# Hybrid trunk: gated convolution, chunked recurrence, MLPs and windowed attention

A Trainium2 kernel in raw Bass, and a series of changes to it. Each change is traced through the code, then its result is given.

The kernel runs a token mixer with a convolution half and a recurrent half, an MLP, sliding-window attention with sinks and a second MLP over 1024 tokens, keeping the residual `X` in SBUF. Dense products split each fp32 operand into a high and a low float32r part: weights go through `WR`, `WH` and `WL` in two slots, activations through `Hh` and `Hl` or, in the second product of an MLP, through `ACh` and `ACl`, and three matmuls per chunk and column half accumulate in PSUM. The recurrence runs in passes `n` from -1 to `NT`; each pass prepares chunk `n + 1`, inverts the triangular blocks of chunk `n` and applies state and output norm for chunk `n - 1`. Each compute engine has its own `body_*` function, and the `Track` objects turn named steps into semaphore counts that the other engines wait for. Many tiles share bytes at fixed offsets, so these waits also guard the reuse of memory between stages.

## The inputs

The reference program's inputs, by name, type and shape:

~~~text
x: float32 [1, 1024, 1024]
norm_mix: float32 [2, 1024]
norm_mlp: float32 [2, 1024]
mlp_up: float32 [2, 1024, 4096]
mlp_down: float32 [2, 4096, 1024]
w_in_ab: float32 [1, 1024, 3328]
conv_w: float32 [1, 3, 512]
shift_mu: float32 [1, 1792]
w0: float32 [1, 512]
w_decay2: float32 [1, 64, 512]
a0: float32 [1, 512]
w_aaa2: float32 [1, 64, 512]
w_gate2: float32 [1, 128, 512]
k_k: float32 [1, 512]
k_a: float32 [1, 512]
r_k: float32 [1, 8, 64]
lnx_w: float32 [1, 512]
lnx_b: float32 [1, 512]
w_out_ab: float32 [1, 1024, 1024]
w_qkv: float32 [1, 1024, 1280]
q_gain: float32 [1, 64]
k_gain: float32 [1, 64]
sinks: float32 [1, 16]
w_o: float32 [1, 1024, 1024]
~~~

## The kernel

This version passes the check below. Parts that the changes do not touch are left out, as marked.

~~~python
from contextlib import ExitStack
import numpy as np
import concourse.bass as bass
from concourse import mybir
from concourse.alu_op_type import AluOpType as ALU
ACT = mybir.ActivationFunctionType
AXX = mybir.AxisListType.X
F32 = mybir.dt.float32
F32R = mybir.dt.float32r
P = 128
D = 1024
S = 1024
KD = D // P
HALF = 512
NT = S // P
RH = 64
NP_ = 4
KAPPA = 0.6065306597126334
EPS = 1e-6
LNX_EPS = 64e-5
LEVELS = 6
MASKED = 4
NQ, NKV = 16, 2
WIN = 192
GF = 4
NG = 4096 // P // GF
C_ID, C_BLK, C_ONE, C_MU, C_MX, C_M0, C_RST, C_DIST = 0, 128, 256, 384, 640, 1408, 1536, 2048
C_I32 = C_M0 + 32
C_END = C_DIST + 2 * WIN
V_MIX, V_MLP, V_MU, V_W0, V_A0, V_KK, V_KA, V_RK, V_LW, V_LB, V_CW, V_QG, V_KG = (
    0, 16, 32, 46, 50, 54, 58, 62, 66, 70, 74, 86, 87)
V_ROWS = 88
V_QS = 88
STAGE = {"in": (0, 0), "out": (26, 26), "mlp0": (34, 34), "qkv": (98, 130), "wo": (108, 140),
         "mlp1": (116, 148)}
A_END = 148 + 96
N_EARLY = 15
N_LATE = 5
H_FILL = {"in": 0, "out": 1, "mlp0": 2, "qkv": 3, "wo": 4, "mlp1": 5}
# ... lines 40 to 64 left out
def hybrid_trunk(nc, x, norm_mix, norm_mlp, mlp_up, mlp_down, w_in_ab, conv_w, shift_mu, w0,
                 w_decay2, a0, w_aaa2, w_gate2, k_k, k_a, r_k, lnx_w, lnx_b, w_out_ab, w_qkv,
                 q_gain, k_gain, sinks, w_o, consts, out):
    ya_dram = nc.dram_tensor("ya_spill", (4, P, S), F32).ap()
    base = 16512
    def at(name, shape, kb, dt=F32):
        return nc.alloc_sbuf_tensor_at(name, [P] + shape, dt, offset=base + int(kb * 1024))
    X = at("residual", [KD, S], 0)
    Hh = at("h_hi", [KD, S], 32, F32R)
    Hl = at("h_lo", [KD, S], 64, F32R)
    WR = at("w_raw", [2, 1024], 96)
    WH = at("w_hi", [2, 1024], 104, F32R)
    WL = at("w_lo", [2, 1024], 112, F32R)
    ACh = at("mlp_hi", [GF, S], 120, F32R)
    ACl = at("mlp_lo", [GF, S], 136, F32R)
    RKV = at("rkv", [12, S], 120)
    WA = at("decay_aaa_in", [S], 168)
    GL = at("gate_in", [S], 172)
# ... lines 83 to 85 left out
    CON = at("constants", [C_END], 189)
    LOR = at("lora_w", [3, 4 * P], 197)
    VT = at("vectors", [96], 203)
    SNK = at("sink_cols", [NQ], 203.375)
    NSNK = at("minus_sinks", [NQ], 203.4375)
    T6 = at("prep_t6", [4, P], 203.5)
    GS = at("decay_ends", [2, 2, 4], 205.5)
    GSR = at("decay_ends_raw", [2, 4], 205.625)
    T7 = at("prep_t7", [4, P], 205.75)
    NR = at("key_norms", [2 * NP_], 188.84375)
    VR = at("group_norms", [2 * NP_], 188.875)
    RI = at("rms_inverse", [S], 203.5)
    SSQ = at("sum_squares", [NT], 188.625)
    RIV = at("rms_inverse_tokens", [2 * NT], 188.6875)
    XIN = at("x_in_tile", [4, KD, P], 120)
    VROW = at("vector_rows", [P], 136)
    T0, T1, T2, T3, T4, T5 = (at(f"prep_t{n}", [4, P], 32 + 2 * n) for n in range(6))
    TIC = at("diag_inv", [8, 32], 44)
    TTC = at("diag_inv_t", [8, 32], 45)
    YLC = at("diag_y", [8, 32], 46)
    MTC = at("diag_mt", [8, 32], 47)
    TOK = at("token_major", [3, 4 * P], 48)
    MTRB = at("mt_rb", [8, 2, P], 56)
    ARBK = at("a_r_b_k_dec", [2, 4, 4, P], 64)
    XLC = at("diag_x", [MASKED, 8, 32], 176)
    NTRK = at("nt_rk", [8, 2, P], 80)
    TIT = at("tri_inv_t", [8, P], 88)
    ZZ = at("z_part", [4 * P], 92)
    UU = at("u_part", [4 * P], 94)
    Y5 = at("half_y", [8, RH], 108)
    TI5 = at("half_inv", [8, RH], 110)
    SQO = at("head_squares", [4, P], 116)
    BON = at("bonus", [2, 4, P], 180)
    SP_ = at("state_in", [4, P], 186)
    GG = at("decay_to_next", [4], 188)
    Q = at("q_then_o", [KD, S], 120)
    K2 = at("k_zero_padded", [NKV, 2, S + RH], 152)
    VP = at("v_padded", [S + 2 * RH], 169.5)
    QR = at("head_roots", [2 * NT], 188.75)
    SQ = at("squares", [S], 198.5)
    QST = at("q_tile", [2, KD, P], 32)
    VST = at("v_window", [2, 2, P], 43)
    VTOK = at("v_token_major", [9, P], 190.5)
    PP = at("probs", [2, NQ, WIN], 50)
    PTA = at("probs_t_a", [NQ, P], 74)
    PTB = at("probs_t_b", [NQ, P], 82)
    STA = at("softmax_stats", [2, 6, NQ], 90)
    with ExitStack() as ctx:
        PS = ctx.enter_context(nc.psum_tensor("ps", [P, 8, HALF], F32))
        def sem(name):
            return ctx.enter_context(nc.semaphore(name))
# ... lines 137 to 149 left out
        def waited(engine, name):
            engine.sem_inc(seq[name], 1)
# ... lines 152 to 154 left out
        def vb(row, n=4, m=P):
            return VT[:, row:row + n].unsqueeze(2).to_broadcast([P, n, m])
        def over(ap, n):
            return ap.unsqueeze(1).to_broadcast([P, n, ap.shape[1]])
        def acc(a_slot, half=None):
            return (PS[:, 2 * a_slot:2 * a_slot + 2, :] if half is None
                    else PS[:, 2 * a_slot + half, :])
        def acc2(a_slot):
            return acc(a_slot).rearrange("p b n -> p (b n)")
# ... lines 164 to 169 left out
        def load_unit(sp, slot, u, src, k=8):
            sp.wait_ge(w_lo, u + 1)
            sp.dma_start(WR[:, slot].rearrange("p (k n) -> p k n", k=k), src).then_inc(w_load[slot], 16)
        def split_hi(act, slot, n, need):
            act.wait_ge(w_load[slot], 16 * n + 16)
            act.wait_ge(acc_done, need)
            nc.scalar.copy(WH[:, slot], WR[:, slot]).then_inc(w_hi, 1)
        def split_lo(dve, slot, u):
            dve.wait_ge(w_hi, u + 1)
            nc.vector.tensor_tensor(WL[:, slot], WR[:, slot], WH[:, slot].bitcast(F32),
                                    ALU.subtract).then_inc(w_lo, 1)
        def load_stage(sp, name, src, units):
            u0, _ = STAGE[name]
            with sp.Fori(0, units // 2) as i:
                for j in range(2):
                    load_unit(sp, j, u0 + 2 * i + j, src[:, :, bass.ds((2 * i + j) * P, P)])
        def load_mlp(sp, l):
            u0, _ = STAGE[f"mlp{l}"]
            with sp.Fori(0, NG) as g:
                for j in range(4):
                    load_unit(sp, j % 2, u0 + 8 * g + j, wup[l][:, :, bass.ds(g * 512 + j * P, P)])
                for d in range(4):
                    src = wdn[l][bass.ds(g, 1)].rearrange("a p k n -> p (a k) n")
                    load_unit(sp, d % 2, u0 + 8 * g + 4 + d, src[:, :, 256 * d:256 * d + 256], k=4)
        def product(t, slot, a_slot, a_half, u, nk, step, off, xh, xl, ready=None, new_unit=True, between=None):
            if new_unit:
                t.wait_ge(w_lo, u + 3)
            t.wait_ge(acc_free[a_slot], a_half + 1)
            for k in range(nk):
                if between and k in between:
                    between[k]()
                if ready is not None:
                    t.wait_ge(ready[0], ready[1] + k + 1)
                w_h = WH[:, slot, k * step + off:k * step + off + P]
                w_l = WL[:, slot, k * step + off:k * step + off + P]
                for ww, xx in ((w_h, xh), (w_h, xl), (w_l, xh)):
                    first, last = k == 0 and ww is w_h and xx is xh, k == nk - 1 and ww is w_l
                    for half in range(2):
                        m = nc.tensor.matmul(acc(a_slot, half), ww,
                                             xx[:, k, half * HALF:(half + 1) * HALF],
                                             start=first, stop=last)
            m.then_inc(acc_done, 1)
        def dense_pe(t, name, units):
            u0, a0_ = STAGE[name]
            fill = H_FILL[name]
            with t.Fori(0, units // 2) as i:
                for j in range(2):
                    product(t, j, j, a0_ // 2 + i, u0 + 2 * i + j, 8, P, 0, Hh, Hl,
                            ready=(h_lo, 8 * fill) if j == 0 else None)
        act_lo = sem("mlp_lo_done")
        out_tr, out_st, out_dma = sem("out_transposed"), sem("out_staged"), [sem("out_dma0"), sem("out_dma1")]
        def out_transposes(t, k):
            chunk_done(t, "end", k)
            t.wait_ge(out_st, k + 1)
            for tile in range(NT):
                m = nc.tensor.transpose(bank(4 + 2 * (k % 2) + tile // 4)[:, tile % 4],
                                        X[:, k, tile * P:tile * P + P], ident)
            m.then_inc(out_tr, 1)
        acc_banks67 = PS[:, 6:8, :].rearrange("p b n -> p (b n)")
        def mlp_pe(t, l):
            u0, a0_ = STAGE[f"mlp{l}"]
            def first_pair(g, after):
                t.wait_ge(w_lo, u0 + 8 * g + 4 + 3)
                t.wait_ge(acc_free[0], a0_ // 2 + 6 * g + 3)
                for n, (m, k) in enumerate(((0, 0), (0, 1), (0, 2), (1, 0), (1, 1), (0, 3), (1, 2), (1, 3))):
                    if n < 3 or k == 3:
                        t.wait_ge(act_lo, 4 * NG * l + 4 * g + 2 + k)
                    if n == 3:
                        t.wait_ge(acc_free[1], a0_ // 2 + 6 * g + 3)
                    if after and (m, k) == (1, 3):
                        after(t, 0)
# ... lines 241 to 247 left out
                    if k == 3:
                        i.then_inc(acc_done, 1)
            def group(g, between, after=None):
                for j in range(4):
# ... lines 252 to 269 left out
        NORMS = {"in": 0, "mlp0": 1, "qkv": 2, "mlp1": 3}
        def chunk_done(engine, name, k):
            a_next = STAGE[name][1] if name in STAGE else A_END
            engine.wait_ge(acc_free[k % 2], (a_next - 8 + k) // 2 + 2)
        def residual_done(engine, name):
            chunk_done(engine, name, KD - 1)
        def norm_pool(pool, name):
            base = 13 * (NORMS[name] - 1)
            TT = nc.gpsimd.tensor_tensor
            for k in range(KD - 1):
                chunk_done(pool, name, k)
                if k:
                    pool.wait_ge(sq_pool, base + 2 * k - 1)
                TT((ST1 if k else ST2)[:, 0:S], X[:, k], X[:, k], ALU.mult).then_inc(sq_pool, 1)
                if k:
                    pool.wait_ge(sq_pool, base + 2 * k)
                    TT(ST2[:, 0:S], ST2[:, 0:S], ST1[:, 0:S], ALU.add).then_inc(sq_pool, 1)
        def norm_act(act, name, row):
            n, f = NORMS[name], H_FILL[name]
            act.wait_ge(acc_done, STAGE[name][1] + 2)
            for k in range(KD):
                chunk_done(act, name, k)
                nc.scalar.activation(Hh[:, k], X[:, k], ACT.Copy, scale=VT[:, row + k:row + k + 1]).then_inc(h_hi, 1)
                if k == 0:
                    chunk_done(act, name, KD - 1)
# ... lines 295 to 299 left out
        def rms_root(act, sums):
            nc.scalar.activation(RIV[:, 0:NT], sums, ACT.Sqrt, bias=VT[:, 90:91], scale=1.0 / D).then_inc(rms_done, 1)
        def rms_spread(act, n):
            act.wait_ge(rinv_tr, n + 1)
            nc.scalar.copy(RI[:, :], PS[:, 4:6, :].rearrange("p b n -> p (b n)")).then_inc(ri_done, 1)
        def rms_invert(dve, n):
            dve.wait_ge(rms_done, n + 1)
            nc.vector.reciprocal(RIV[:, 0:NT], RIV[:, 0:NT]).then_inc(rinv_done, 1)
# ... lines 308 to 322 left out
            def sums():
                t.wait_ge(ss_add, n)
                for tile in range(NT):
                    m = nc.tensor.matmul(PS[:, 4, tile:tile + 1], ST2[:, tile * P:tile * P + P], ones[:, 0:1],
                                         start=True, stop=True)
                m.then_inc(ss_tok, 1)
            def spread():
                t.wait_ge(rinv_done, n + 1)
                for tile in range(NT):
                    m = nc.tensor.transpose(bank(4 + tile // 4)[:, tile % 4],
                                            RIV[:, tile:tile + 1].to_broadcast([P, P]), ident)
                m.then_inc(rinv_tr, 1)
            return {5: spread} if name == "in" else {2: sums, 5: spread}
        def bank(n):
            return PS[:, n, :].rearrange("p (a m) -> p a m", m=P)
        def scale_out(dve, dst, slot):
            nc.vector.tensor_tensor(dst, acc2(slot), RI[:, :], ALU.mult).then_inc(acc_free[slot], 1)
        def h_lo_split(dve, f, k, src, pos=None):
            pos = k if pos is None else pos
            dve.wait_ge(h_hi, 8 * f + pos + 1)
            nc.vector.tensor_tensor(Hl[:, k], src, Hh[:, k].bitcast(F32), ALU.subtract).then_inc(h_lo, 1)
# ... lines 344 to 359 left out
        def out_copy(act, k):
            j = k % 2
            act.wait_ge(out_tr, k + 1)
            act.wait_ge(out_dma[j], 16 * (k // 2) + 16)
            nc.scalar.copy(OT[:, j].rearrange("p t n -> p (t n)"),
                           PS[:, 4 + 2 * j:6 + 2 * j, :].rearrange("p b n -> p (b n)")).then_inc(out_st, 1)
# ... lines 366 to 383 left out
        def residual_act(act, name, units):
            u0, a0_ = STAGE[name]
            with act.Fori(0, units // 2) as i:
                for j in range(2):
                    split_hi(act, 1 - j, u0 // 2 + i + j, a0_ + 2 * i + j + 2)
# ... lines 389 to 401 left out
            def splits(first, end):
                with act.Fori(first, end) as i:
                    for j in range(2):
                        split_hi(act, 1 - j, i + j, 2 * i + j + 2)
# ... lines 406 to 411 left out
        def in_dve(dve):
            dve.wait_ge(h_lo, NT)
            nc.vector.memset(ST2[:, 0:2], 0.0).then_inc(conv_zero, 1)
            dve.wait_ge(conv_zero, 1)
            dve.wait_ge(ri_done, 1)
            with dve.Fori(0, 2) as i:
                for q in range(2):
                    for r in range(3):
                        j = 3 * q + r
                        split_lo(dve, (j + 1) % 2, 6 * i + j + 1)
                        dve.wait_ge(acc_done, 6 * i + j + 3)
                        dve.wait_ge(conv_done, 2 * i + q + 1)
                        scale_out(dve, (ST0[:, 0:S], ST1[:, 0:S], WA[:, 0:S])[r], j % 2)
                    g = 2 * i + q
                    w = VT[:, bass.ds(V_CW + g, 1)], VT[:, bass.ds(V_CW + 4 + g, 1)], \
                        VT[:, bass.ds(V_CW + 8 + g, 1)]
                    dve.wait_ge(acc_free[q], 3 * i + q + 3)
                    cu = ST2
                    nc.vector.tensor_tensor(cu[:, 2:S + 2], ST1[:, 0:S], WA[:, :], ALU.mult).then_inc(conv_step, 1)
# ... lines 431 to 448 left out
            def rkv_shift(i, j):
                shift(dve, 2 * i + (2 + j), 2 * i + j, j, i + 7, RKV[:, bass.ds(2 * i + j, 1), :])
# ... lines 451 to 455 left out
            for j in range(2):
                rkv_shift(5, j)
        def shift(dve, n, m, slot, half, dst):
            st = (ST0, ST1)[slot]
            dve.wait_ge(acc_done, 2 * half + (slot + 3))
            dve.wait_ge(shift_done, n + 1)
            scale_out(dve, st[:, 1:S + 1], slot)
            dve.wait_ge(acc_free[slot], half + 2)
            nc.vector.tensor_tensor(dst, st[:, 0:S].unsqueeze(1), st[:, 1:S + 1].unsqueeze(1), ALU.subtract)\
                .then_inc(shift_diff, 1)
# ... lines 466 to 470 left out
            def __init__(self, name, steps):
                self.sem, self.steps, self.next = sem(name), steps, 0
            def done(self, instruction, step):
                assert self.steps[self.next] == step, (self.steps[self.next], step)
                self.next = (self.next + 1) % len(self.steps)
                instruction.then_inc(self.sem, 1)
            def wait(self, engine, chunk, step):
                engine.wait_ge(self.sem, len(self.steps) * chunk + (self.steps.index(step) + 1))
# ... lines 479 to 481 left out
        prep_act = Track("prep_act", ["sq", "sw", "a", "nrm", "spread", "e1x", "e1", "e2", "g"])
        prep_dve = Track("prep_dve", ["kkr", "zws", "zas", "scan", "mid", "max", "end", "rcp", "d", "dx", "ka", "k2", "kkn",
                                      "a_dec", "k_dec", "b0", "r_dec", "b_dec", "bon"])
        lev_pe = Track("levels_pe", ["diag", "y0", "dt0", "y1", "dt1", "y2", "dt2", "y3", "dt3"])
        lev_act = Track("levels_act", ["y0", "y1", "y2", "y3"])
        lev_dve = Track("levels_dve", ["mtc", "i", "x0", "tt", "ti", "i0", "tt0", "i1", "tt1", "i2", "tt2", "i3", "tt3"])
        lev_pool = Track("levels_pool", ["x"])
        inv_pe = Track("inverse_pe", ["p1_0", "p1_1", "p2_0", "p2_1", "tok1", "tok3", "y4", "tok2", "dtt4", "dt4", "z",
                                      "y5", "dtt5"])
        inv_act = Track("inverse_act", ["tok1", "tok3", "half", "y4", "full", "tok2", "z", "y5"])
        inv_dve = Track("inverse_dve", ["m0", "m1", "n0", "n1", "t4", "tt4_0", "tt4_1", "tt5"])
        st_pe = Track("state_pe", ["u", "o"])
        sums_pe = Track("state_sums_pe", ["s"])
        st_act = Track("state_act", ["o"])
        st_dve = Track("state_dve", ["u", "s1_0", "s1_1", "s2_0", "s2_1"])
        next_dve = Track("next_decay_dve", ["gg"])
        out_pe = Track("out_pe", ["mean", "var", "vt", "gate"])
        out_act = Track("out_act", ["sq", "sd", "spread"])
        out_dve = Track("out_dve", ["d", "rcp", "m1", "m4", "yb"])
        out_pool = Track("out_pool", ["m2"])
        state_zero, blocks_zero = sem("state_zero"), sem("inverse_blocks_zero")
        B_T, B_Y, B_M, B_Z, B_H, B_PREP, B_OUT = 0, 1, (2, 3), 4, 5, 6, 7
        A_, R_, B_, K_ = 0, 1, 2, 3
        TOK_SLOT = {"tok1": (0, B_M[0]), "tok2": (1, B_M[0]), "tok3": (2, B_M[1])}
        def at_start(tile, n):
            return isinstance(tile, int) and tile < n
        def part(c, first):
            return RKV[:, first:first + 4, c * P:c * P + P]
        def quarter(i):
            return slice(32 * i, 32 * i + 32)
        def half_rows(i):
            return slice(RH * i, RH * i + RH)
        def block_bank(n, w):
            return PS[:, n, :].rearrange("p (h m) -> p h m", m=w)
        def by_parity(ap):
            return ap.rearrange("p (j g) m -> p g j m", g=2)
        def diag_const(col, heads=8):
            return over(CON[:, col:col + 32], heads)
        def by_head(ap, cols):
            return (ap.rearrange("p a (g m) -> p (a g) m", m=RH), cols.unsqueeze(2).to_broadcast([P, 2 * NP_, RH]))
        def state_blocks(par):
            return SP_[half_rows(par), :, half_rows(par)]
        def body_pe(t, n):
# ... lines 525 to 527 left out
            MM, TR = nc.tensor.matmul, nc.tensor.transpose
            def diag_products(bank_n, left, right):
                for h in range(8):
                    for q in range(4):
                        m = MM(block_bank(bank_n, 32)[quarter(q), h], left[quarter(q), h], right[quarter(q), h],
                               start=True, stop=True)
                return m
            def level_y(k):
                if k:
                    lev_dve.wait(t, n, f"i{k - 1}")
                    lev_pool.wait(t, n, "x")
                else:
                    lev_dve.wait(t, n, "ti")
                lev_pe.done(diag_products(B_Y, XLC[:, k], TIC), f"y{k}")
            def level_dt(k):
                lev_act.wait(t, n, f"y{k}")
                if k:
                    lev_dve.wait(t, n, f"tt{k - 1}")
                lev_pe.done(diag_products(B_T, TTC, YLC), f"dt{k}")
            def row_products(q, b):
# ... lines 548 to 554 left out
            def to_tokens(name):
                for p in range(4):
                    src = {"tok1": ARBK[:, s, B_, p], "tok2": ARBK[:, s, K_, p],
                           "tok3": RKV[:, 8 + p, n * P:n * P + P]}[name]
                    m = TR(bank(TOK_SLOT[name][1])[:, p], src, ident)
                inv_pe.done(m, name)
            top, low = half_rows(0), half_rows(1)
            if inv:
                prep_dve.wait(t, n, "b_dec")
                if state:
                    lev_dve.wait(t, c, "tt3")
                    lev_act.wait(t, c, "y3")
                for p in range(4):
# ... lines 568 to 665 left out
            if inv:
                lev_dve.wait(t, n, "i3")
                if prep:
                    prep_dve.wait(t, e, "zas")
# ... lines 670 to 678 left out
                for p in range(4):
                    MM(bank(B_Z)[:, p], ARBK[:, s, A_, p], SP_[:, p], start=(p == 0), stop=False, skip_group_check=True)
                inv_act.wait(t, n, "tok1")
                to_tokens("tok2")
                inv_act.wait(t, n, "y4")
                lev_dve.wait(t, n, "tt3")
                for b in two:
                    q0, q1 = quarter(2 * b), quarter(2 * b + 1)
# ... lines 687 to 693 left out
            if prep:
                prep_dve.wait(t, e, "kkn")
                prep_pool.wait(t, e, "rk2")
                prep_pe.done(MM(bank(B_PREP), blk, T7[:, :], start=True, stop=True), "bon")
            if inv:
                inv_act.wait(t, n, "tok3")
                for h in range(8):
                    m = MM(PS[:, B_Z, RH * h:RH * h + RH], NTRK[:, h, 0], TOK[:, 2, RH * h:RH * h + RH],
                           start=False, stop=True, skip_group_check=True)
                inv_pe.done(m, "z")
                inv_act.wait(t, n, "half")
                inv_dve.wait(t, n, "tt4_1")
                for h in range(8):
                    m = MM(block_bank(B_H, RH)[low, h], MTRB[top, h, 0, low], TI5[top, h], start=True, stop=True)
                inv_pe.done(m, "y5")
            if state:
                out_dve.wait(t, c, "m1")
                for p in range(4):
                    m = MM(bank(B_OUT)[:, p], LOR[:, 2, p * P:(p + 1) * P], GL[:, c * P:c * P + P],
                           start=True, stop=True)
                out_pe.done(m, "gate")
            if inv:
                inv_act.wait(t, n, "y5")
                for h in range(8):
                    m = MM(block_bank(B_H, RH)[top, h], Y5[low, h], TIT[low, h, low], start=True, stop=True)
                inv_pe.done(m, "dtt5")
        def body_act(act, n):
            inv, state, prep = 0 <= n < NT, n > 0, n + 1 < NT
            c, e = n - 1, n + 1
            A = nc.scalar.activation
            def level_y(k):
                lev_pe.wait(act, n, f"y{k}")
                lev_act.done(nc.scalar.copy(YLC[:, :], block_bank(B_Y, 32)[:, 0:8]), f"y{k}")
            def tokens(name):
                slot, bank_n = TOK_SLOT[name]
                inv_pe.wait(act, n, name)
                inv_act.done(nc.scalar.copy(TOK[:, slot], PS[:, bank_n]), name)
            if prep:
                prep_dve.wait(act, e, "kkr")
                prep_act.done(A(T6[:, :], T5[:, :], ACT.Square), "sq")
            if state:
                st_pe.wait(act, c, "o")
                waited(act, "act")
                st_act.done(nc.scalar.copy(part(c, 4), bank(B_OUT)), "o")
# ... lines 738 to 764 left out
            if n == NT:
                mixed_act(act, 2)
            if inv:
                tokens("tok1")
                level_y(3)
            if state:
                out_dve.wait(act, c, "rcp")
                dst, src = by_head(SQO[:, :], VR[:, :])
                out_act.done(nc.scalar.copy(dst, src), "spread")
            if n == NT:
                mixed_act(act, 3)
            if inv:
                tokens("tok3")
                lev_dve.wait(act, n, "i3")
                nc.scalar.copy(TI5[quarter(0), :, 0:32], TIC[quarter(0)])
                inv_act.done(nc.scalar.copy(TI5[quarter(1), :, 32:RH], TIC[quarter(1)]), "half")
                inv_pe.wait(act, n, "y4")
                inv_act.done(nc.scalar.copy(YLC[:, :], block_bank(B_H, 32)[:, 0:8]), "y4")
            if prep:
                prep_dve.wait(act, e, "dx")
                prep_act.done(A(T4[:, :], T4[:, :], ACT.Exp, scale=-KAPPA), "e1x")
                prep_act.done(A(T2[:, :], T3[:, :], ACT.Exp, scale=-KAPPA), "e1")
                prep_act.wait(act, e, "e1")
                prep_act.done(A(T3[:, :], T3[:, :], ACT.Exp, scale=KAPPA), "e2")
            if inv:
                lev_dve.wait(act, n, "tt3")
                if state:
                    st_pe.wait(act, c, "u")
                for q in range(4):
                    m = nc.scalar.copy(TIT[quarter(q), :, quarter(q)], TTC[quarter(q)])
                inv_act.done(m, "full")
                tokens("tok2")
            if prep:
                prep_dve.wait(act, e, "end")
                prep_act.done(A(GS[:, e % 2], GSR[:, :], ACT.Exp, scale=-KAPPA), "g")
            if inv:
                inv_pe.wait(act, n, "z")
                inv_act.done(nc.scalar.copy(ZZ[:, :], PS[:, B_Z]), "z")
                inv_pe.wait(act, n, "y5")
                inv_act.done(nc.scalar.copy(Y5[RH:P], block_bank(B_H, RH)[RH:P]), "y5")
        def body_dve(dve, n):
            inv, state, prep = 0 <= n < NT, n > 0, n + 1 < NT
            c, e = n - 1, n + 1
            V, L, W = prep_dve, lev_dve, inv_dve
            TT, STT = nc.vector.tensor_tensor, nc.vector.scalar_tensor_tensor
            q0, q1, q2, q3 = (quarter(i) for i in range(4))
            def masked_products(q, b, step):
                inv_pe.wait(dve, n, f"p{q + 1}_{b}")
                W.done(TT((MTRB, NTRK)[q][:, 4 * b:4 * b + 4].rearrange("p (j g) a m -> p g j (a m)", g=2),
                          PS[:, B_M[0]:B_M[0] + 2].rearrange("p g (j m) -> p g j m", j=2),
                          CON[:, C_MU:C_MU + 2 * P].unsqueeze(1).unsqueeze(1).to_broadcast([P, 2, 2, 2 * P]),
                          ALU.mult), step)
            def level_sum(k):
                lev_pe.wait(dve, n, f"dt{k}")
                L.wait(dve, n, f"tt{k - 1}" if k else "ti")
                L.done(TT(TIC[:, :], TIC[:, :], block_bank(B_T, 32)[:, 0:8], ALU.add), f"i{k}")
            def level_transpose(k):
                L.wait(dve, n, f"i{k}")
                L.done(nc.vector.transpose(TTC[:, :], TIC[:, :]), f"tt{k}")
            def state_step(op, other, waits, steps):
                for par in two:
                    waits(par)
                    st_dve.done(TT(state_blocks(par), other(par), state_blocks(par), op), steps + str(par))
# ... lines 828 to 840 left out
            if state:
                st_pe.wait(dve, c, "u")
                st_dve.done(nc.vector.tensor_copy(UU[:, :], PS[:, B_M[1]]), "u")
            if prep:
# ... lines 845 to 866 left out
            if prep:
                V.wait(dve, e, "scan")
                V.done(nc.vector.tensor_copy(GSR[:, 0], T2[:, :, 63]), "mid")
            if inv:
                level_sum(0)
            if state:
                out_pe.wait(dve, c, "mean")
                out_dve.done(STT(part(c, 4), bank(B_OUT), -1.0 / RH, part(c, 4), ALU.mult, ALU.add), "d")
            if n == NT:
                mixed_dve(dve, 0)
                mixed_dve(dve, 1)
            if prep:
                prep_act.wait(dve, e, "nrm")
                V.done(nc.vector.tensor_scalar(NR[:, :], NR[:, :], 1e-12, None, ALU.max), "max")
            if inv:
                level_transpose(0)
            if prep:
                V.wait(dve, e, "mid")
                V.done(TT(GSR[:, 1], T2[:, :, 127], GSR[:, 0], ALU.subtract), "end")
            if inv:
# ... lines 887 to 893 left out
                V.done(TT(T3[:, :], T2[:, :], GSR[:, 0].unsqueeze(2).to_broadcast([P, 4, P]), ALU.subtract), "d")
            if inv:
                level_transpose(1)
                masked_products(1, 1, "n1")
                level_sum(2)
            if state:
                out_act.wait(dve, c, "sd")
                out_dve.done(nc.vector.reciprocal(VR[:, :], VR[:, :]), "rcp")
            if n == NT:
                mixed_dve(dve, 2)
                mixed_dve(dve, 3)
            if inv:
                level_transpose(2)
            if prep:
                V.wait(dve, e, "d")
                V.done(TT(T4[:, :], T3[:, :], T0[:, :], ALU.subtract), "dx")
            if inv:
                level_sum(3)
            if prep:
# ... lines 913 to 925 left out
            if inv:
                inv_pe.wait(dve, n, "dt4")
                W.done(nc.vector.tensor_copy(TI5[q1, :, 0:32], block_bank(B_H, 32)[q1, 8:16]), "t4")
                W.done(nc.vector.tensor_copy(TIT[q0, :, q1], block_bank(B_H, 32)[q0, 8:16]), "tt4_0")
# ... lines 930 to 941 left out
            if state:
                out_pool.wait(dve, c, "m2")
                prep_pool.wait(dve, c, "lb")
                out_dve.done(TT(part(c, 4), part(c, 4), BON[:, c % 2], ALU.add), "m4")
            if prep:
# ... lines 947 to 950 left out
            if inv:
                inv_pe.wait(dve, n, "dtt5")
                W.done(nc.vector.tensor_copy(TIT[0:RH, :, RH:P], block_bank(B_H, RH)[0:RH]), "tt5")
            if inv and prep:
# ... lines 955 to 960 left out
        def body_pool(pool, n):
            inv, state, prep = 0 <= n < NT, n > 0, n + 1 < NT
            c, e = n - 1, n + 1
            TT = nc.gpsimd.tensor_tensor
            if inv:
                prep_dve.wait(pool, n, "bon")
                prep_pool.done(TT(BON[:, n % 2], BON[:, n % 2], vb(V_LB), ALU.add), "lb")
                lev_dve.wait(pool, n, "mtc")
                lev_pool.done(TT(XLC[:, 1:MASKED], MTC[:, :].unsqueeze(1).to_broadcast([P, MASKED - 1, 8, 32]),
                                 CON[:, C_MX + 32:C_MX + 32 * MASKED].rearrange("p (k m) -> p k m", m=32).unsqueeze(2)
                                 .to_broadcast([P, MASKED - 1, 8, 32]), ALU.mult), "x")
            if prep:
                prep_dve.wait(pool, e, "k2")
                prep_pool.done(TT(T7[:, :], T0[:, :], part(e, 0), ALU.mult), "rk")
                prep_pool.wait(pool, e, "rk")
                prep_pool.done(TT(T7[:, :], T7[:, :], vb(V_RK), ALU.mult), "rk2")
            if state:
                out_dve.wait(pool, c, "m1")
                out_pool.done(TT(part(c, 4), part(c, 4), vb(V_LW), ALU.mult), "m2")
        ya_back = sem("ya_back")
        def mixed_source(k):
            return RKV[:, k + 8] if k < 4 else RKV[:, k - 4]
        def mixed_act(act, k):
            if k == 0:
                act.wait_ge(ya_back, 16)
            if k == 4:
                out_dve.wait(act, NT - 1, "yb")
            nc.scalar.copy(Hh[:, k], mixed_source(k)).then_inc(h_hi, 1)
            if k == 0:
                split_hi(act, 0, 13, 28)
        def mixed_dve(dve, k):
            h_lo_split(dve, 1, k, mixed_source(k))
            if k == 0:
                split_lo(dve, 0, 26)
# ... lines 995 to 998 left out
        SQB = (SQ[:, 0:S], ST2[:, 0:S])
        STB = (ST0[:, 0:S], ST1[:, 0:S])
        def qkv_pe(t):
            u0, a0_ = STAGE["qkv"]
            def unit(j, slot, half, between, ready=None):
                product(t, slot, slot, a0_ // 2 + half, u0 + j, 8, P, 0, Hh, Hl, ready=ready, between=between)
            def mean_square(n, slot):
                t.wait_ge(qk_sq, n + 1)
                for tile in range(NT):
                    m = nc.tensor.matmul(PS[:, 4, 2 * tile:2 * tile + 2], SQB[slot][:, tile * P:tile * P + P],
                                         blk[:, 0:P:RH], start=True, stop=True)
                m.then_inc(qk_ms, 1)
            def spread(n, slot):
                t.wait_ge(qk_ex, n + 1)
                t.wait_ge(qk_norm, n + 2)
                for tile in range(NT):
                    m = nc.tensor.transpose(bank(6 + tile // 4)[:, tile % 4],
                                            SQB[slot][:, tile * P:tile * P + P], ident)
                m.then_inc(qk_tr, 1)
            def norm_steps(n, slot):
                return {3: lambda: mean_square(n, slot), 6: lambda: spread(n, slot)}
            def v_transposes():
                t.wait_ge(acc_free[1], a0_ // 2 + 2)
                t.wait_ge(pads_zero, 3)
                t.wait_ge(qk_norm, 3)
# ... lines 1024 to 1036 left out
        def qkv_act(act):
            u0, a0_ = STAGE["qkv"]
            def inverse_root(n, slot):
                act.wait_ge(qk_norm, 3 if at_start(n, 2) and n == 1 else n + 1)
                nc.scalar.activation(SQB[slot], STB[slot], ACT.Square).then_inc(qk_sq, 1)
                act.wait_ge(qk_ms, n + 1)
# ... lines 1043 to 1047 left out
            def step(j, slot, i, n):
                split_hi(act, slot, u0 // 2 + i + 1, a0_ + j + 3)
                if n is not None:
                    act.wait_ge(acc_free[slot], a0_ // 2 + i + 2)
                    inverse_root(n, slot)
            split_hi(act, 1, u0 // 2, a0_ + 2)
# ... lines 1054 to 1056 left out
            with act.Fori(0, 3) as i:
                step(2 * i + 3, 1, i + 1, 2 * i + 2)
                step(2 * i + 4, 0, i + 2, 2 * i + 3)
            act.wait_ge(acc_free[1], a0_ // 2 + 6)
            inverse_root(8, 1)
        def qkv_dve(dve):
            u0, a0_ = STAGE["qkv"]
            def stage(j, slot, n, dst):
                dve.wait_ge(acc_done, a0_ + j + 3)
                if n is not None:
                    dve.wait_ge(qk_norm, 3 if at_start(n, 2) and n == 1 else n + 1)
                scale_out(dve, dst, slot)
            def invert(n):
                dve.wait_ge(qk_sd, n + 1)
                nc.vector.reciprocal(QR[:, :], QR[:, :]).then_inc(qk_rc, 1)
                dve.wait_ge(qk_tr, n + 1)
            def norm(n, slot, dst):
                invert(n)
                nc.vector.scalar_tensor_tensor(dst, STB[slot], VT[:, V_QS:V_QS + 1], acc_banks67, ALU.mult,
                                               ALU.mult).then_inc(qk_norm, 1)
            def q(n):
                return Q[:, bass.ds(n, 1), :].rearrange("p a n -> p (a n)")
# ... lines 1079 to 1117 left out
        def score_banks(g):
            return PS[:, 2 * (g % 2):2 * (g % 2) + 2, 0:2 * WIN]
        def q_tile(pool, tile, s):
            if not at_start(tile, 2):
                sc_pe.wait(pool, tile - 2, "sc3")
                waited(pool, "pool")
            q_pool.done(nc.gpsimd.tensor_copy(QST[:, s], Q[:, :, bass.ds(tile * P, P)]), "q")
        def v_tile(pool, tile, s):
            if not at_start(tile, 2):
                pv_pe.wait(pool, tile - 2, "pv")
                waited(pool, "pool")
            v_pool.done(nc.gpsimd.tensor_copy(VST[:, s], VTOK[:, bass.ds(tile, 2), :]), "v")
# ... lines 1130 to 1218 left out
        def rest_copy(dve, tile, g):
            pv_pe.wait(dve, tile, f"tb{g}")
            if g == 0 and not at_start(tile, 1):
                pv_pe.wait(dve, tile - 1, "pv")
            pv_dve.done(nc.vector.tensor_copy(PTB[0:RH, 4 * g:4 * g + 4], bank(5)[0:RH]), f"e{g}")
# ... lines 1224 to 1264 left out
        def attn_split(eng, act):
            for k in range(KD):
                if act:
                    if k == 0:
                        pv_act.wait(eng, NT - 1, "o1")
                    nc.scalar.copy(Hh[:, k], Q[:, k]).then_inc(h_hi, 1)
                else:
                    h_lo_split(eng, 4, k, Q[:, k])
        OT = at("out_chunk", [2, NT, P], 32)
        GX = [b[:, 0:S].rearrange("p (k n) -> p k n", k=KD) for b in (ST1, ST2)]
        def x_banks(tile):
            return PS[:, 2 * (tile % 2):2 * (tile % 2) + 2, :].rearrange("p b (k n) -> p (b k) n", n=P)
        PARAMETER_ROWS = [(V_MIX, norm_mix.rearrange("l (k p) -> (l k) p", p=P)),
# ... lines 1278 to 1288 left out
        def _(sp):
# ... lines 1290 to 1299 left out
            sp.dma_start(LOR[0:RH, 0], w_decay2[0]).then_inc(late_in, 16)
            sp.dma_start(LOR[RH:P, 1], w_aaa2[0]).then_inc(late_in, 16)
            sp.dma_start(LOR[:, 2], w_gate2[0]).then_inc(late_in, 16)
            sp.dma_start(SNK[:, :], sinks.to_broadcast([P, NQ])).then_inc(late_in, 16)
            for j in two:
                load_unit(sp, j, 12 + j, win[:, :, 3072 + P * j:3072 + P * j + P])
            with sp.Fori(0, 6) as i:
                for j in two:
                    load_unit(sp, j, 14 + 2 * i + j, win[:, :, bass.ds(i * 256 + (1536 + P * j), P)])
            inv_pe.wait(sp, NT - 1, "p2_1")
            load_stage(sp, "out", wout, 8)
            load_mlp(sp, 0)
            u0 = STAGE["qkv"][0]
            sp.wait_ge(w_lo, STAGE["mlp0"][0] + 1)
            sp.dma_start(CON[:, C_DIST:], consts[:, C_DIST:]).then_inc(dist_in, 16)
            for j in two:
                load_unit(sp, j, u0 + j, wqkv[:, :, S + P * j:S + P * j + P])
            with sp.Fori(0, 4) as i:
                for j in two:
# ... lines 1319 to 1332 left out
        def _(pool):
            pool.sem_inc(gl_free, 1)
            nc.gpsimd.memset(VT[:, 90:91], EPS).then_inc(eps_set, 1)
            nc.gpsimd.memset(VT[:, 91:92], LNX_EPS).then_inc(eps_set, 1)
            nc.gpsimd.memset(LOR[:, 0:2], 0.0).then_inc(lora_zero, 1)
            xin = x[0].rearrange("(t p) (k n) -> t p k n", p=P, n=P)
            for tile in range(NT):
# ... lines 1340 to 1343 left out
            for g in range(4):
                pool.wait_ge(conv_done, g + 2)
                pool.dma_start(ya_dram[g], GL[:, :]).then_inc(ya_out, 16)
                pool.wait_ge(ya_out, 16 * g + 16)
                pool.sem_inc(gl_free, 1)
            pool.wait_ge(lora_act, 2)
            pool.wait_ge(late_in, 16 * N_LATE)
            pool.wait_ge(shift_done, 2 + 14)
            nc.gpsimd.memset(SP_[:, :], 0.0).then_inc(state_zero, 1)
            nc.gpsimd.memset(TIT[:, :, :], 0.0).then_inc(blocks_zero, 1)
            nc.gpsimd.memset(TI5[0:RH], 0.0).then_inc(blocks_zero, 1)
            pool.wait_ge(blocks_zero, 2)
            for n in range(-1, NT):
                body_pool(pool, n)
            inv_pe.wait(pool, NT - 1, "tok3")
            pool.dma_start(RKV[:, 8:12], ya_dram.rearrange("g p n -> p g n")).then_inc(ya_back, 16)
            body_pool(pool, NT)
            norm_pool(pool, "mlp0")
            residual_done(pool, "mlp0")
            nc.gpsimd.memset(K2[:, :, :, :], 0.0).then_inc(pads_zero, 1)
            nc.gpsimd.memset(VP[:, 0:RH], 0.0).then_inc(pads_zero, 1)
            nc.gpsimd.memset(VP[:, RH + S:], 0.0).then_inc(pads_zero, 1)
            norm_pool(pool, "qkv")
            pool.wait_ge(qk_norm, 3)
            for kv in two:
# ... lines 1369 to 1372 left out
            q_pool.wait(pool, 0, "q")
            nc.gpsimd.memset(PTB[RH:P], 0.0).then_inc(ptb_zero, 1)
            pool.wait_ge(ptb_zero, 1)
            attention(pool, round_pool)
            norm_pool(pool, "mlp1")
        def x_high(act, tile):
            act.wait_ge(x_gain, tile + 1)
            nc.scalar.copy(Hh[:, :, tile * P:tile * P + P], GX[tile % 2]).then_inc(h_hi, 1)
        @block.scalar
        def _(act):
            for row, src in PARAMETER_ROWS[7:]:
                act.dma_start(VROW[row:row + src.shape[0], :], src).then_inc(const_in, 16)
            for half in two:
                act.dma_start(VROW[V_QG:V_QG + 1, RH * half:RH * half + RH], q_gain).then_inc(const_in, 16)
                act.dma_start(VROW[V_KG:V_KG + 1, RH * half:RH * half + RH], k_gain).then_inc(const_in, 16)
            for tile in range(NT):
                cols = slice(tile * P, tile * P + P)
                act.wait_ge(x_tr, tile + 3)
                nc.scalar.copy(X[:, :, cols], x_banks(tile)).then_inc(x_ev, 1)
                if tile == NT - 1:
                    x_high(act, tile)
# ... lines 1394 to 1511 left out
_INS = ["x", "norm_mix", "norm_mlp", "mlp_up", "mlp_down", "w_in_ab", "conv_w", "shift_mu", "w0", "w_decay2",
        "a0", "w_aaa2", "w_gate2", "k_k", "k_a", "r_k", "lnx_w", "lnx_b", "w_out_ab", "w_qkv", "q_gain",
        "k_gain", "sinks", "w_o"]
def kernel(**inputs):
# ... lines 1516 to 1519 left out
    for name in _INS + ["consts"]:
        a = shape_constants() if name == "consts" else np.ascontiguousarray(inputs[name])
        arrays[f"in_{name}"] = a
        args[name] = nc.dram_tensor(f"in_{name}", a.shape, mybir.dt.from_np(a.dtype), kind="ExternalInput").ap()
    args["out"] = nc.dram_tensor("out_0", (1, S, D), F32, kind="ExternalOutput").ap()
# ... lines 1525 to 1528 left out
~~~

## The check

Each version is built for the chip and then run in the instruction-level simulator with its race detector on. The run must end, and the outputs must be finite and agree with the reference within bounds. A version can fail by a data race (a PSUM bank conflict among them), a semaphore race, a deadlock, NaN or inf, wrong values, a read of memory that it has not written, or a refusal by the build. The simulator fills memory that was never written with NaN and refuses most reads of bytes that still belong to an earlier tile.

## Change 1, to the kernel above

~~~diff
--- before.py
+++ after.py
@@ -771,8 +771,6 @@
                 out_dve.wait(act, c, "rcp")
                 dst, src = by_head(SQO[:, :], VR[:, :])
                 out_act.done(nc.scalar.copy(dst, src), "spread")
-            if n == NT:
-                mixed_act(act, 3)
             if inv:
                 tokens("tok3")
                 lev_dve.wait(act, n, "i3")
@@ -794,6 +792,9 @@
                     m = nc.scalar.copy(TIT[quarter(q), :, quarter(q)], TTC[quarter(q)])
                 inv_act.done(m, "full")
                 tokens("tok2")
+                if n == NT - 1:
+                    mixed_act(act, 0)
+                    mixed_act(act, 1)
             if prep:
                 prep_dve.wait(act, e, "end")
                 prep_act.done(A(GS[:, e % 2], GSR[:, :], ACT.Exp, scale=-KAPPA), "g")
~~~

The change drops `mixed_act(act, 3)` from the `n == NT` pass of `body_act` and calls `mixed_act(act, 0)` and `mixed_act(act, 1)` after `tokens("tok2")` in pass `NT - 1`. Two things are to be checked: whether `ya_back` can reach 16 without any later step of `body_act`, and whether each chunk of `Hh` is written once, in the order that the `h_hi` waits of `h_lo_split` count.

`mixed_act(act, 0)` waits for `ya_back` at 16, which one gpsimd DMA raises after `body_pool(pool, NT - 1)` and `inv_pe.wait(pool, NT - 1, "tok3")`. `inv_pe` lists `"tok3"` ahead of `"tok2"`, so a scalar queue that has left `tokens("tok2")` is past that step, and its `"spread"` of the pass is issued too. The first place holds.

`h_lo_split` with fill 1 waits for `h_hi` at 9, 10, 11 and 12 for chunks 0 to 3, by position. The passing kernel therefore already copies chunks 0 and 1 ahead of its `mixed_act(act, 2)`, and the diff deletes only the call for chunk 3. `Hh[:, 0]` is now copied twice.

The first copy brings `h_hi` to 9 and lets `mixed_dve(dve, 0)` read `Hh[:, 0]` in its subtraction. The second copy waits only for `ya_back`, already 16; `mixed_act` asks for no `h_lo` count. The scalar engine can overwrite `Hh[:, 0]` under the vector engine's read. The positions from 11 on are also shifted, but the repeated copy of chunk 0 is itself position 11, so it comes first.

Verdict: it fails with a data race.

Result: the version failed with a data race.

~~~text
RaceCondition: Single-core race (core 0)
WRITE(h_hi_50) without proper synchronization with prior op READ(h_hi_50) which is DVE instruction #522, but this WRITE is only synchronized with DVE instructions through #521.
Prior Instruction I-11241 : DVE TensorTensor wait:S[h_hi_done]>=9 out=[dt.float32r@h_lo_51_set:[[8192, 128], [1, 1024]]] in=[dt.float32@rkv_57_set+8192:[[12288, 128], [1, 1024]], dt.float32@h_hi_50_set:[[8192, 128], [1, 1024]]] op=AluOpType.subtract  update:S[h_lo_done]++1
Current Instruction I-1408 : ACT TensorCopy wait:S[ya_back]>=16 out=[dt.float32r@h_hi_50_set:[[8192, 128], [1, 1024]]] in=[dt.float32@rkv_57_set+8192:[[12288, 128], [1, 1024]]]  update:S[h_hi_done]++1
~~~

## Change 2, to the kernel above

~~~diff
--- before.py
+++ after.py
@@ -802,6 +802,11 @@
                 inv_act.done(nc.scalar.copy(ZZ[:, :], PS[:, B_Z]), "z")
                 inv_pe.wait(act, n, "y5")
                 inv_act.done(nc.scalar.copy(Y5[RH:P], block_bank(B_H, RH)[RH:P]), "y5")
+                if n == NT - 1:
+                    inv_pe.wait(act, n, "dtt5")
+                    split_hi(act, 1, 13, 28)
+                    mixed_act(act, 2)
+                    mixed_act(act, 3)
         def body_dve(dve, n):
             inv, state, prep = 0 <= n < NT, n > 0, n + 1 < NT
             c, e = n - 1, n + 1
@@ -873,8 +878,7 @@
                 out_pe.wait(dve, c, "mean")
                 out_dve.done(STT(part(c, 4), bank(B_OUT), -1.0 / RH, part(c, 4), ALU.mult, ALU.add), "d")
             if n == NT:
-                mixed_dve(dve, 0)
-                mixed_dve(dve, 1)
+                mixed_dve(dve, 2)
             if prep:
                 prep_act.wait(dve, e, "nrm")
                 V.done(nc.vector.tensor_scalar(NR[:, :], NR[:, :], 1e-12, None, ALU.max), "max")
@@ -900,7 +904,6 @@
                 out_act.wait(dve, c, "sd")
                 out_dve.done(nc.vector.reciprocal(VR[:, :], VR[:, :]), "rcp")
             if n == NT:
-                mixed_dve(dve, 2)
                 mixed_dve(dve, 3)
             if inv:
                 level_transpose(2)
~~~

The change adds a `dtt5` wait, `split_hi(act, 1, 13, 28)` and `mixed_act` for chunks 2 and 3 to `body_act` at `NT - 1`, and reduces the `mixed_dve` calls at `NT` to chunks 2 and 3. Two things are to be checked: whether `WH[:, 1]`, `Hh[:, 2]` and `Hh[:, 3]` overwrite only finished tiles, and whether `h_hi` and `w_hi` counts match the chunks and slots their waiters read.

`WH` starts at 104 with 4 KB per slot, so `WH[:, 1]` covers 108 to 112, the bytes of `Y5` and `TI5`. The tensor engine reads `TI5` in `"y5"` and `Y5` in `"dtt5"`. Matmuls complete in program order, as the TensorE page of the Trainium skill states, so `inv_pe.wait(act, n, "dtt5")` closes both. `Hh[:, 2]` and `Hh[:, 3]` cover 40 to 48, but what decides is their source.

`mixed_source(2)` is `RKV[:, 10]`, part of the `RKV[:, 8:12]` that gpsimd reloads by DMA with `ya_back`. `mixed_act` waits for `ya_back` only under `if k == 0:`. No such wait can stand ahead of `level_y(3)`: `body_pool(pool, NT - 1)` needs `"m1"`, which lies behind `level_sum(3)` on the vector queue, and that needs scalar step `"y3"`.

The scalar engine thus arrives having waited for `"dtt5"`, `w_load[1]` and `acc_done`, none of which says anything of the DMA. Its read of `RKV[:, 10]` races the reload. The counts are wrong as well, since `h_hi` 9 now stands for chunk 2, but `mixed_dve(dve, 2)` waits in the later pass `NT`.

Verdict: it fails with a data race.

Result: the version failed with a data race.

~~~text
RaceCondition: Single-core race (core 0)
READ(rkv_57) without proper synchronization with prior op WRITE(rkv_57) that updates ya_back to 16, but this READ only waited on ya_back >= 0. The prior op is SDMA packets on SWDGE queue 0 (qPoolDynamic) engines 0,1,2,3,4,5,6,7,8,9,10,11,12,13,14,15 (#12 on engine 0).
Prior Instruction I-614 :  PL DMACopy wait:S[inverse_pe]>=97 out=[dt.float32@rkv_57_set+8192:[[12288, 128], [1024, 4], [1, 1024]]] in=[dt.float32@ya_spill_set:[[1024, 128], [131072, 4], [1, 1024]]] queue=qPoolDynamic mode=Copy oob_is_err=True cce_op=AluOpType.bypass single_packet=False ant_dge_precooked=False  update:S[ya_back]+=16
Current Instruction I-1400 : ACT TensorCopy out=[dt.float32r@h_hi_50_set+2048:[[8192, 128], [1, 1024]]] in=[dt.float32@rkv_57_set+10240:[[12288, 128], [1, 1024]]]  update:S[h_hi_done]++1
~~~

## Change 3, to the kernel above

~~~diff
--- before.py
+++ after.py
@@ -488,7 +488,8 @@
         lev_pool = Track("levels_pool", ["x"])
         inv_pe = Track("inverse_pe", ["p1_0", "p1_1", "p2_0", "p2_1", "tok1", "tok3", "y4", "tok2", "dtt4", "dt4", "z",
                                       "y5", "dtt5"])
-        inv_act = Track("inverse_act", ["tok1", "tok3", "half", "y4", "full", "tok2", "z", "y5"])
+        inv_act = Track("inverse_act", ["tok1", "tok3", "half", "y4", "tok2", "z", "y5"])
+        inv_pool = Track("inverse_pool", ["full"])
         inv_dve = Track("inverse_dve", ["m0", "m1", "n0", "n1", "t4", "tt4_0", "tt4_1", "tt5"])
         st_pe = Track("state_pe", ["u", "o"])
         sums_pe = Track("state_sums_pe", ["s"])
@@ -714,6 +715,7 @@
                 out_pe.done(m, "gate")
             if inv:
                 inv_act.wait(t, n, "y5")
+                inv_pool.wait(t, n, "full")
                 for h in range(8):
                     m = MM(block_bank(B_H, RH)[top, h], Y5[low, h], TIT[low, h, low], start=True, stop=True)
                 inv_pe.done(m, "dtt5")
@@ -787,12 +789,6 @@
                 prep_act.wait(act, e, "e1")
                 prep_act.done(A(T3[:, :], T3[:, :], ACT.Exp, scale=KAPPA), "e2")
             if inv:
-                lev_dve.wait(act, n, "tt3")
-                if state:
-                    st_pe.wait(act, c, "u")
-                for q in range(4):
-                    m = nc.scalar.copy(TIT[quarter(q), :, quarter(q)], TTC[quarter(q)])
-                inv_act.done(m, "full")
                 tokens("tok2")
             if prep:
                 prep_dve.wait(act, e, "end")
@@ -974,6 +970,18 @@
                 prep_pool.done(TT(T7[:, :], T0[:, :], part(e, 0), ALU.mult), "rk")
                 prep_pool.wait(pool, e, "rk")
                 prep_pool.done(TT(T7[:, :], T7[:, :], vb(V_RK), ALU.mult), "rk2")
+            if inv:
+                lev_dve.wait(pool, n, "tt3")
+                if state:
+                    st_pe.wait(pool, c, "u")
+                if prep:
+                    prep_pool.wait(pool, e, "rk2")
+                else:
+                    lev_pool.wait(pool, n, "x")
+                for q in range(4):
+                    m = nc.gpsimd.tensor_copy(TIT[quarter(q), :, quarter(q)], TTC[quarter(q)])
+                inv_pool.done(m, "full")
+                inv_pool.wait(pool, n, "full")
             if state:
                 out_dve.wait(pool, c, "m1")
                 out_pool.done(TT(part(c, 4), part(c, 4), vb(V_LW), ALU.mult), "m2")
~~~

The change moves the four copies from `TTC` into the diagonal blocks of `TIT` from `body_act` to `body_pool`, with step `"full"` now on `inv_pool`. Two things are to be checked: whether every tensor-engine read of those `TIT` blocks is ordered after `inv_pool` `"full"`, and whether `TTC` keeps its values until the gpsimd copies have read them.

The printed tensor-engine read of the diagonal blocks is the `"dtt5"` loop with `TIT[low, h, low]`, and `inv_pool.wait(t, n, "full")` stands right ahead of it. Matmuls start in program order, as the TensorE page of the Trainium skill states, so the wait also covers what that queue issues in pass `n + 1`. The `"z"` and `"y5"` loops before it read `NTRK`, `TOK`, `MTRB` and `TI5`. Against the older blocks the copies keep the guard `st_pe.wait(pool, c, "u")`. The scalar queue has already waited for `"o"`, which `st_pe` lists after `"u"`, and no longer makes that read of `TTC`. The wait can be met: the tensor queue already awaits `"tt3"` and `"rk2"` earlier in the pass, and the vector engine takes `"u"` before `level_sum(0)`.

`TTC` gets its last value of the pass at `"tt3"`, for which gpsimd waits. The vector queue then waits for `"dtt5"` before its `"tt5"`, and `"dtt5"` stands behind `"full"`, so its writes of pass `n + 1` follow the four copies. In pass `NT`, `mixed_act(act, 3)` reuses those bytes as `Hh[:, 3]` behind `"rcp"`, later on the same vector queue. Blocks and source are both ordered.

Verdict: it passes the check.

Result: the version passed the check.

## Change 4, to the kernel above

~~~diff
--- before.py
+++ after.py
@@ -982,7 +982,7 @@
             return RKV[:, k + 8] if k < 4 else RKV[:, k - 4]
         def mixed_act(act, k):
             if k == 0:
-                act.wait_ge(ya_back, 16)
+                act.wait_ge(ya_back, 32)
             if k == 4:
                 out_dve.wait(act, NT - 1, "yb")
             nc.scalar.copy(Hh[:, k], mixed_source(k)).then_inc(h_hi, 1)
@@ -1306,7 +1306,6 @@
             with sp.Fori(0, 6) as i:
                 for j in two:
                     load_unit(sp, j, 14 + 2 * i + j, win[:, :, bass.ds(i * 256 + (1536 + P * j), P)])
-            inv_pe.wait(sp, NT - 1, "p2_1")
             load_stage(sp, "out", wout, 8)
             load_mlp(sp, 0)
             u0 = STAGE["qkv"][0]
@@ -1355,8 +1354,13 @@
             pool.wait_ge(blocks_zero, 2)
             for n in range(-1, NT):
                 body_pool(pool, n)
+                if n == NT - 2:
+                    inv_pe.wait(pool, n, "tok3")
+                    pool.dma_start(RKV[:, 8:12, 0:S - P], ya_dram.rearrange("g p n -> p g n")[:, :, 0:S - P])\
+                        .then_inc(ya_back, 16)
             inv_pe.wait(pool, NT - 1, "tok3")
-            pool.dma_start(RKV[:, 8:12], ya_dram.rearrange("g p n -> p g n")).then_inc(ya_back, 16)
+            pool.dma_start(RKV[:, 8:12, S - P:], ya_dram.rearrange("g p n -> p g n")[:, :, S - P:])\
+                .then_inc(ya_back, 16)
             body_pool(pool, NT)
             norm_pool(pool, "mlp0")
             residual_done(pool, "mlp0")
~~~

The change splits the `ya_dram` reload of `RKV[:, 8:12]` into two DMAs, the first after `"tok3"` of pass `NT - 2`, raises the `ya_back` wait to 32, and removes the `"p2_1"` wait before `load_stage(sp, "out", wout, 8)`. Two things are to be checked: whether all reads of `RKV[:, 8:12, 0:S - P]` precede the first DMA, and whether `WR` is free when the unguarded loads land.

`to_tokens("tok3")` reads column block `n` as `RKV[:, 8 + p, n * P:n * P + P]`. With `S` 1024 and `P` 128 the first DMA covers columns 0 to 895, blocks 0 to 6, and waits for `"tok3"` of pass 6, the last of them; transposes are matmuls and complete in program order. `body_pool(pool, 6)` has also waited for `"bon"` of chunk 6. Block 7 goes with the second DMA, behind `"tok3"` of pass 7. Each DMA adds 16, so `ya_back` holds 32 only when every engine of both has landed its data, as the DMA page of the Trainium skill describes.

`WR` covers 96 to 104, between `UU`, which ends at 96, and `WH`, which starts at 104. `load_unit` keeps `sp.wait_ge(w_lo, u + 1)`. `product` expects unit `u` at `u + 3`, so `u + 1` means that `split_lo` of unit `u - 2`, the slot's previous user, is done; that split waits for `w_hi`, so both reads are over. Units 26 and 27 wait for 27 and 28, and unit 28 for `split_lo(dve, 0, 26)`. The slots are free without `"p2_1"`.

Verdict: it passes the check.

Result: the version passed the check.

## Change 5, to the kernel above

~~~diff
--- before.py
+++ after.py
@@ -114,7 +114,7 @@
     UU = at("u_part", [4 * P], 94)
     Y5 = at("half_y", [8, RH], 108)
     TI5 = at("half_inv", [8, RH], 110)
-    SQO = at("head_squares", [4, P], 116)
+    SQO = at("head_squares", [4, P], 184)
     BON = at("bonus", [2, 4, P], 180)
     SP_ = at("state_in", [4, P], 186)
     GG = at("decay_to_next", [4], 188)
@@ -218,6 +218,28 @@
                             ready=(h_lo, 8 * fill) if j == 0 else None)
         act_lo = sem("mlp_lo_done")
         out_tr, out_st, out_dma = sem("out_transposed"), sem("out_staged"), [sem("out_dma0"), sem("out_dma1")]
+        def out_part(t, j, ks):
+            u0, a0_ = STAGE["out"]
+            if ks[0] == 0:
+                t.wait_ge(w_lo, u0 + j + 3)
+                t.wait_ge(acc_free[j], a0_ // 2 + 1)
+            for k in ks:
+                t.wait_ge(h_lo, 8 * H_FILL["out"] + k + 1)
+                w_h, w_l = WH[:, j, k * P:k * P + P], WL[:, j, k * P:k * P + P]
+                for ww, xx in ((w_h, Hh), (w_h, Hl), (w_l, Hh)):
+                    first, last = k == 0 and ww is w_h and xx is Hh, k == 7 and ww is w_l
+                    for half in range(2):
+                        m = nc.tensor.matmul(acc(j, half), ww, xx[:, k, half * HALF:(half + 1) * HALF],
+                                             start=first, stop=last, skip_group_check=True)
+            if ks[-1] == 7:
+                m.then_inc(acc_done, 1)
+        def out_pe_rest(t):
+            u0, a0_ = STAGE["out"]
+            for j in range(2):
+                out_part(t, j, (4, 5, 6, 7))
+            with t.Fori(1, 4) as i:
+                for j in range(2):
+                    product(t, j, j, a0_ // 2 + i, u0 + 2 * i + j, 8, P, 0, Hh, Hl)
         def out_transposes(t, k):
             chunk_done(t, "end", k)
             t.wait_ge(out_st, k + 1)
~~~

The change moves `SQO` from offset 116 to 184 and defines `out_part` and `out_pe_rest`, which compute the `"out"` products in parts; the diff shows no call to `out_pe_rest`. Two things are to be checked: whether the bytes at 184 to 186 belong to no other live tile while `SQO` is in use, and whether every `"out"` product is issued once with the `acc_done` increments its waiters expect.

`SQO` holds `[4, P]` in fp32, 2048 bytes per partition, so from 184 it ends at 186. `XLC` fills 176 to 180, `BON` with `[2, 4, P]` fills 180 to 184, and `SP_` starts at 186, so these tiles of the passes abut. Accesses go by the name `SQO`, so writer and readers move together under the same `Track` waits. The scratch rows `ST0`, `ST1` and `ST2`, whose offsets are not printed, are ordered on both sides: gpsimd waits for `shift_done` at 16 before it clears `SP_`, and `norm_pool(pool, "mlp0")` writes `ST2` after `acc_free[0]` reaches 15, the drain of `"out"` unit 0. That product needs chunk 4 of `Hh`, which waits for `"yb"`, the last step of the output norm.

`out_part` is called inside `out_pe_rest`, and the kernel above, which passes, has neither name, so its lines call neither. A definition emits no instruction. `STAGE` puts `"out"` at 26 and `"mlp0"` at 34: eight products, each closed by one `m.then_inc(acc_done, 1)` in `product`. `norm_act` still waits for 34 + 2 and still gets that count.

Verdict: it passes the check.

Result: the version passed the check.
